# A change to a kernel

A Trainium2 kernel in raw Bass. Each change is traced through the code before it is run; then its result is given, and at the end why.

## The inputs

From the reference program:

~~~python
D_MODEL = 1024
BATCH = 1
SEQ = 512
DEPTH = 2
CHUNK = 64
N_EVEN = (DEPTH + 1) // 2
N_ODD = DEPTH // 2
LRU_WIDTH = 512
LRU_BLOCKS = 8
LRU_BLOCK = LRU_WIDTH // LRU_BLOCKS
LRU_CONV = 4
LRU_C = 8.0
SB_HEADS = 8
SB_HEAD_DIM = 64
SB_WIDTH = SB_HEADS * SB_HEAD_DIM
SB_QBLOCK = 128
EVEN_IN = 2 * LRU_WIDTH + 3 * SB_WIDTH
EVEN_MIX = LRU_WIDTH + SB_WIDTH
SW_HEADS = 16
SW_KV_HEADS = 4
SW_GROUPS = SW_HEADS // SW_KV_HEADS
SW_HEAD_DIM = 64
SW_WINDOW = 128
SW_WINDOW_CHUNKS = SW_WINDOW // CHUNK
ODD_IN = (SW_HEADS + 2 * SW_KV_HEADS) * SW_HEAD_DIM
ROPE_THETA = 10000.0
D_FF = 2816
FFN_CONV = 3
RMS_EPS = 1e-6
kernel_name = "hybrid_rglru_stickbreak_swa_convffn"
~~~

The reference program's inputs, by name, type and shape:

~~~text
x: float32 [1, 512, 1024]
positions: int32 [1, 512]
even_w_in: float32 [1, 1024, 2560]
even_conv_w: float32 [1, 4, 512]
even_conv_b: float32 [1, 512]
lru_w_a: float32 [1, 8, 64, 64]
lru_b_a: float32 [1, 8, 64]
lru_w_x: float32 [1, 8, 64, 64]
lru_b_x: float32 [1, 8, 64]
lru_lambda: float32 [1, 512]
even_w_out: float32 [1, 1024, 1024]
odd_w_qkv: float32 [1, 1024, 1536]
odd_sinks: float32 [1, 16]
odd_w_o: float32 [1, 1024, 1024]
ffn_w_up: float32 [2, 1024, 5632]
ffn_conv_w: float32 [2, 3, 5632]
ffn_conv_b: float32 [2, 5632]
ffn_w_down: float32 [2, 2816, 1024]
norm_mix_pre: float32 [2, 1024]
norm_mix_post: float32 [2, 1024]
norm_ffn_pre: float32 [2, 1024]
norm_ffn_post: float32 [2, 1024]
~~~

## The kernel

This version passes the check below. Parts that the changes do not touch are left out, as marked.

~~~python
from contextlib import ExitStack
import numpy as np
import concourse.bass as bass
from concourse import mybir
F32 = mybir.dt.float32
F32R = mybir.dt.float32r
BF16 = mybir.dt.bfloat16
I32 = mybir.dt.int32
ALU = mybir.AluOpType
ACT = mybir.ActivationFunctionType
AX = mybir.AxisListType
P = 128
T = 512
D = 1024
DT = D // P
TT = T // P
LRU = 512
LT = LRU // P
HD = 64
SB_HEADS = 8
F = 2816
FT = F // P
CHUNK = 64
NCH = T // CHUNK
KV = 4
# ... lines 26 to 28 left out
RING = 3
UK = 8
DOWN_K = [(0, 8), (8, 16), (16, FT)]
N_IN, N_OUT, N_UP, N_DOWN, N_QKV = 10, 4, FT, 4 * len(DOWN_K), 6
U_IN = 0
U_OUT = [N_IN, 0]
U_UP = [U_OUT[0] + N_OUT, 0]
U_DOWN = [U_UP[0] + N_UP, 0]
U_QKV = U_DOWN[0] + N_DOWN
U_OUT[1] = U_QKV + N_QKV
U_UP[1] = U_OUT[1] + N_OUT
# ... lines 40 to 46 stand in the diff
V_ROWSF = 4 * 2 * FT
def group_of(u):
    shift = 0
    for layer in range(2):
        if u >= U_DOWN[layer] + N_DOWN:
            shift += G_SHIFT
        elif u >= U_DOWN[layer]:
            return U_DOWN[layer] - shift + (u - U_DOWN[layer]) // len(DOWN_K)
    return u - shift
def dmas_of(u):
    for layer in range(2):
# ... lines 58 to 62 left out
def build(nc, io, out):
# ... lines 64 to 88 left out
    hx_hi = place("hx_hi", [P, DT, T], F32R)
    hx_lo = place("hx_lo", [P, DT, T], F32R)
    const = place("const", [P, 4 * P + 2], F32)
    ident, ones, tri, mask = (const[:, P * i:P * i + P] for i in range(4))
# ... lines 93 to 98 left out
    nlam = place("nlam", [P, LT], F32)
    plam = place("plam", [P, LT], F32)
# ... lines 101 to 108 left out
    sumsq = place("sumsq", [P, T], F32)
# ... lines 110 to 118 left out
    sq = [at(f"sq{b}", [P, T], F32, tmp0 + 2 * b * T * 4) for b in range(2)]
# ... lines 120 to 136 left out
    y_hi = inbig("y_hi", [P, DT, T], F32R)
    y_lo = inbig("y_lo", [P, DT, T], F32R)
    mix0 = big.at_
    assert start_end + 2 * LT * P * 4 <= mix0
    lru_a = at("lru_a", [P, LT, T], F32, big0 + LT * T * 4)
    lru_th = at("lru_th", [P, LT, T], F32, big0 + (DT + LT) * T * 4)
# ... lines 143 to 146 left out
    xc = inbig("xc", [P, LT, T], F32)
    gr = inbig("gr", [P, LT, T], F32)
    lru_r = inbig("lru_r", [P, LT, T], F32)
    lru_i = inbig("lru_i", [P, LT, T], F32)
    big.at_ = att0
    SPAN = sum(T - P * j for j in range(TT))
    OFF = [0, T, 2 * T, T + (T - P)]
    z_s = [inbig(f"z_s{b}", [P, SPAN], F32) for b in range(3)]
    sp_lo = [at(f"sp_lo{b}", [P, SPAN], F32R, big.at_ + b * SPAN * 4) for b in range(2)]
    sp = [inbig(f"sp{b}", [P, SPAN], F32) for b in range(2)]
    sp_hi = [inbig("sp_hi0", [P, SPAN], F32R), at("sp_hi1", [P, SPAN], F32R, tmp0)]
# ... lines 158 to 167 left out
    ps = es.enter_context(nc.psum_tensor("ps", [P, 8 * T], F32))
    def bank(b, n=1):
        return ps[:, T * b:T * (b + n)]
    def group_banks(g):
        return 2 * (g % 3)
# ... lines 173 to 176 left out
    w_hi_done, w_lo_done, unit_done, group_evac = (sem(n) for n in (
        "w_hi_done", "w_lo_done", "unit_done", "group_evac"))
    zeroed, consts_cast, vec_mm, vec_done, xt_mm, xt_copied = (sem(n) for n in (
        "zeroed", "consts_cast", "vec_mm", "vec_done", "xt_mm", "xt_copied"))
    hx_hi_done, hx_ready, post_t, x_new, m_copied = (sem(n) for n in (
        "hx_hi_done", "hx_ready", "post_t", "x_new", "m_copied"))
    sq_done, sum_done, ms_mm, std_done, rcol_done, diag_done, bc_mm, rbc_done = (sem(n) for n in (
        "sq_done", "sum_done", "ms_mm", "std_done", "rcol_done", "diag_done", "bc_mm", "rbc_done"))
    setup_v, setup_a = sem("setup_v"), sem("setup_a")
    xc_center, xc_tap, gate_mm, gate_act, lru_act, lru_dve = (sem(n) for n in (
        "xc_center", "xc_tap", "gate_mm", "gate_act", "lru_act", "lru_dve"))
    y_hi_done, y_ready = sem("y_hi_done"), sem("y_ready")
    z_mm, z_copied, abs_done, exp_done, ln_done, sp_done, sp_hi_done, sp_lo_done = (sem(n) for n in (
# ... lines 190 to 202 left out
    def ffn_vec(layer, what, j):
        return FFN_TAPS + V_ROWSF * layer + 2 * FT * what + j
    def gain(which, layer, i):
        c = 16 * which + 8 * layer + i
        return vec[:, c:c + 1]
    def col(c):
# ... lines 209 to 214 stand in the diff
        def slot_free(u, i=None, per=0):
            if i is not None:
                sp_.wait_ge(unit_done, i * per + (u - RING + 1))
            elif u >= RING:
                sp_.wait_ge(unit_done, u - RING + 1)
        def load(u, src, dst=None):
            s = u % RING
            sp_.dma_start(w_raw[s][:] if dst is None else dst, src).then_inc(w_loaded[s], 16)
# ... lines 223 to 227 left out
        def load_cols(u, w, c0):
            slot_free(u)
            load(u, cols(w, c0), whole(u % RING))
        w_in, w_qkv = io["even_w_in"][0], io["odd_w_qkv"][0]
# ... lines 232 to 268 left out
        for layer in range(2):
            if layer == 1:
                for j, c0 in enumerate((D, 0, 256)):
                    load_cols(U_QKV + j, w_qkv, c0)
                def swap(i):
                    for b in range(2):
                        sp_.wait_ge(rope_raw, 2 * i + b + 1)
# ... lines 276 to 299 stand in the diff
                for b in range(2):
                    load(u, cols(w_up, j * P + F * b, P), w_raw[u % RING][:, :, b, :])
            for j in range(2):
                load_up(U_UP[layer] + j, j)
            with sp_.Fori(0, 6) as i:
                for j in range(RING):
                    load_up(U_UP[layer] + 2 + j, i * RING + (2 + j), i)
# ... lines 307 to 309 left out
            with sp_.Fori(0, 4) as i:
                for c, (k0, k1) in enumerate(DOWN_K):
                    u = U_DOWN[layer] + c
                    slot_free(u, i, RING)
                    src = w_down[k0 * P:k1 * P, bass.ds(i * 256, 256)].rearrange("(k p) n -> p k n", p=P)
                    load(u, src, whole(u % RING, k1 - k0))
        ov = out[0].rearrange("(t p) d -> p t d", p=P)
        for i in range(DT):
            sp_.wait_ge(out_copied, i + 1)
            sp_.dma_start(ov[:, :, P * i:P * i + P], out_s[:, :, P * i:P * i + P]).then_inc(stored, 16)
        sp_.wait_ge(stored, 16 * DT)
    @block.gpsimd
    def _(pool):
# ... lines 323 to 336 stand in the diff
    def _(act):
        def split_hi(u, k=UK, i=None, per=RING, cnt=0):
            s = u % RING
            at_ = loaded_at(u)
            act.wait_ge(w_loaded[s], at_ if i is None else i * cnt + at_)
# ... lines 342 to 350 stand in the diff
            act.activation(std[:], bank(7)[:, 0:TT], ACT.Sqrt, scale=1.0 / D, bias=eps).then_inc(std_done, 1)
        eps = narrow[:, 9, 0:1]
        split_hi(0)
        act.wait_ge(vec_done, 1)
        for i in range(DT):
            act.wait_ge(xt_copied, i + 1)
            act.activation(hx_hi[:, i, :], x[:, i, :], ACT.Identity, scale=gain(0, 0, i)).then_inc(hx_hi_done, 1)
# ... lines 358 to 362 left out
        act.wait_ge(setup_v, 1)
        act.activation(narrow[:, 1, 0:LT], narrow[:, 0, 0:LT], ACT.Exp, scale=-1.0).then_inc(setup_a, 1)
        def sines():
            act.wait_ge(setup_v, 2)
            act.activation(sin_t[:], ang[:], ACT.Sin).then_inc(setup_a, 1)
            act.activation(cos_t[:], angc[:], ACT.Sin).then_inc(setup_a, 1)
        for u in range(N_IN):
            g = group_of(u)
            if u < 2:
                act.wait_ge(group_evac, g + 1)
                for b in range(2):
                    t = 2 * u + b
                    act.activation(xc[:, t, :], (ug, uv)[b][:], ACT.Identity, scale=col(V_CONV + 12 + t),
                                   bias=col(V_CONVB + t)).then_inc(xc_center, 1)
            if u + 2 >= 3:
# ... lines 378 to 400 stand in the diff
            if h >= 2:
                act.wait_ge(cum_mm, h - 1)
            act.activation(sp[b][:], z_s[h % 3][:], ACT.Abs).then_inc(abs_done, 1)
            act.wait_ge(abs_done, h + 1)
            act.activation(sp[b][:], sp[b][:], ACT.Exp, scale=-1.0).then_inc(exp_done, 1)
            act.wait_ge(exp_done, h + 1)
            act.activation(sp[b][:], sp[b][:], ACT.Ln, bias=1.0).then_inc(ln_done, 1)
        def sb_weights(h):
            act.wait_ge(t_done, h + 1)
            act.activation(z_s[h % 3][:], z_s[h % 3][:], ACT.Exp).then_inc(w_done, 1)
# ... lines 411 to 429 stand in the diff
            for i in range(DT):
                act.wait_ge(x_new, DT * bi + i + 1)
                act.activation(hx_hi[:, i, :], x[:, i, :], ACT.Identity, scale=gain(which, layer, i)).then_inc(hx_hi_done, 1)
                square(n + 1, i, x[:, i, :])
            split_hi(u + 2)
# ... lines 435 to 443 left out
        def m_squares(n, u, mp, b):
            if b == 0:
                act.wait_ge(m_copied, 4 * (n // 2) + mp + 1)
            else:
                act.wait_ge(group_evac, group_of(u) + 1)
            square(n, 2 * mp + b, m[:, 2 * mp + b, :])
        def ffn_up(layer, j, u, i=None):
            f = FT * layer + j
            g = group_of(u)
            act.wait_ge(scaled, f + 1)
            if i is not None or j or layer:
                act.wait_ge(prod_done, f)
            act.activation(cg[:], ug[:], ACT.Identity, scale=col(ffn_vec(layer, 2, j)), bias=col(ffn_vec(layer, 3, j))).then_inc(center, 1)
            act.wait_ge(group_evac, g + 1 if i is None else i * RING + (g + 1))
# ... lines 458 to 479 stand in the diff
                    u = U_DOWN[layer] + 3 * mp + c
                    if c == 2:
                        for b in range(2):
                            m_squares(4 * layer + 3, u, mp, b)
                    v = u + 2
                    if v < U_DOWN[layer] + N_DOWN:
                        k0, k1 = DOWN_K[(3 * mp + c + 2) % 3]
                        split_hi(v, k1 - k0)
                    elif v < N_UNITS:
                        split_hi(v)
        out_projection(0, 1)
# ... lines 491 to 499 stand in the diff
                for e in range(8):
                    if e == 0:
                        act.wait_ge(negm_done, c + 1)
                        if c >= 2:
                            act.wait_ge(pt_mm, 2 * (c - 1))
                    bk = bank(2 * (c % 2), 2).rearrange("p (e k) -> p e k", k=P)
                    act.activation(prob[c % 2][:, e, 0:kw], bk[:, e, 0:kw], ACT.Exp, bias=narrow[:, 4 * (c % 2), e:e + 1],
                                   accum_out=narrow[:, 4 * (c % 2) + 1, e:e + 1]).then_inc(p_done, 1)
                act.activation(narrow[:, 4 * (c % 2) + 2, 0:8], narrow[:, 4 * (c % 2) + 3, 0:8], ACT.Exp).then_inc(ex_done, 1)
# ... lines 509 to 527 left out
    def _(dve):
        def split_lo(u, k=UK, i=None):
            s = u % RING
            dve.wait_ge(w_hi_done, u + 1 if i is None else i * RING + (u + 1))
            dve.tensor_tensor(w_lo[s][:, 0:k], w_raw[s][:, 0:k], w_hi[s][:, 0:k], ALU.subtract).then_inc(w_lo_done, 1)
# ... lines 533 to 541 left out
        def spread(n):
            dve.wait_ge(bc_mm, n + 1)
            dve.tensor_copy(rbc[:], bank(6)).then_inc(rbc_done, 1)
# ... lines 545 to 590 left out
        def softplus_lambda():
# ... lines 592 to 603 left out
            step(dve.tensor_scalar(plam[:], q, 8.0, None, ALU.mult))
            dve.tensor_scalar(nlam[:], q, -8.0, None, ALU.mult).then_inc(setup_v, 1)
        def rotary_signs():
            dve.wait_ge(setup_a, 3)
            step(dve.tensor_scalar(sin_t[:], sin_t[:], rope_sign, None, ALU.mult))
            dve.wait_ge(sink_in, 16)
# ... lines 610 to 615 stand in the diff
            if u == 0:
                dve.wait_ge(rbc_done, 1)
            b0 = group_banks(g)
# ... lines 619 to 647 left out
            if u + 2 >= 3:
                split_lo(u + 2)
            if u == 2:
                rotary_angles()
# ... lines 652 to 674 stand in the diff
                dve.wait_ge(av_mm, h - 2)
            dve.tensor_copy(z_s[h % 3][:], bank(0, 3)[:, 0:SPAN]).then_inc(z_copied, 1)
        def sb_t(h):
            dve.wait_ge(cum_mm, h + 1)
            dve.tensor_tensor(z_s[h % 3][:], z_s[h % 3][:], bank(3, 3)[:, 0:SPAN], ALU.subtract).then_inc(t_done, 1)
        def sb_out(ti):
# ... lines 681 to 702 stand in the diff
            for b in range(2):
                dve.tensor_copy(m[:, 2 * mp + b, :], bank(pair + b)).then_inc(group_evac if b else m_copied, 1)
        def out_projection(layer, n):
            for j in range(N_OUT):
                u = U_OUT[layer] + j
                m_copy(n, u, j, group_banks(group_of(u)))
                if j > 0:
                    split_lo(u + 2)
        def residual(bi, n, which, layer, i):
            dve.scalar_tensor_tensor(out=m[:, i, :], in0=m[:, i, :], scalar=gain(which, layer, i), in1=bank(6),
                                     op0=ALU.mult, op1=ALU.mult).then_inc(post_t, 1)
            dve.wait_ge(post_t, DT * bi + i + 1)
            dve.tensor_tensor(x[:, i, :], x[:, i, :], m[:, i, :], ALU.add).then_inc(x_new, 1)
# ... lines 716 to 731 left out
        def ffn_up(layer, j, u, i=None):
            f = FT * layer + j
            g = group_of(u)
            b0 = group_banks(g)
            dve.wait_ge(unit_done, u + 1 if i is None else i * RING + (u + 1))
            if i is not None or j or layer:
                dve.wait_ge(tapped, 4 * f)
            dve.tensor_tensor(ug[:], bank(b0), rbc[:], ALU.mult).then_inc(scaled, 1)
            dve.tensor_tensor(uv[:], bank(b0 + 1), rbc[:], ALU.mult).then_inc(group_evac, 1)
            for s in (1, 2):
                for b, (src, dst) in enumerate(((ug, cg), (uv, cv))):
                    if s == 1:
                        dve.wait_ge(center, 2 * f + b + 1)
                    else:
# ... lines 746 to 768 stand in the diff
                    u = U_DOWN[layer] + 3 * mp + c
                    if c == 2:
                        m_copy(4 * layer + 3, u, mp, group_banks(group_of(u)))
# ... lines 772 to 781 left out
        def rope_finish(i, unit_):
            for b in range(2):
                dve.wait_ge(rope_sw[b], 64 * (i + 1))
                dve.tensor_tensor(rsw[b][:], rsw[b][:], sin_t[:], ALU.mult).then_inc(rope_mul, 1)
                dve.tensor_tensor(rp[b][:], rp[b][:], cos_t[:], ALU.mult).then_inc(rope_mul, 1)
            for b in range(2):
                dve.wait_ge(rope_mul, 4 * i + 2 * b + 2)
                if unit_ == "k":
                    for h in range(2):
                        hh = slice(HD * h, HD * h + HD)
                        dve.tensor_tensor(kr[hh, 2 * b + h, :], rp[b][hh, :], rsw[b][hh, :], ALU.add).then_inc(rope_done, 1)
# ... lines 793 to 799 stand in the diff
            b0 = group_banks(group_of(u))
            if last is not None:
# ... lines 802 to 808 stand in the diff
                dve.wait_ge(group_evac, group_of(u) + 1)
                dve.tensor_copy(narrow[:, 8, 0:1], rcol[:, 0:1]).then_inc(v_raw, 1)
            else:
                i, dst = pairs[k]
                dve.wait_ge(rope_done, 2 * i + 2) if i else None
                for b in range(2):
                    if k == 0:
                        dve.tensor_tensor(rp[b][:], bank(b0 + b), rbc[:], ALU.mult).then_inc(rope_raw, 1)
                    else:
                        dve.scalar_tensor_tensor(out=rp[b][:], in0=bank(b0 + b), scalar=SCALE, in1=rbc[:], op0=ALU.mult, op1=ALU.mult).then_inc(rope_raw, 1)
# ... lines 819 to 827 stand in the diff
            dve.wait_ge(s_mm, c + 1)
            bk = bank(2 * (c % 2), 2).rearrange("p (e k) -> p e k", k=P)
            if c >= 2:
                dve.wait_ge(ex_done, c - 1)
            dve.tensor_reduce(narrow[:, o, 0:8], bk[:, :, 0:kw], AX.X, ALU.max).then_inc(smax_done, 1)
            dve.wait_ge(smax_done, c + 1)
            dve.tensor_tensor(narrow[:, o, 0:8], narrow[:, o, 0:8], sink[:], ALU.max).then_inc(sw_step, 1)
            dve.wait_ge(sw_step, 4 * c + 1)
            dve.tensor_tensor(narrow[:, o + 3, 0:8], sink[:], narrow[:, o, 0:8], ALU.subtract).then_inc(sw_step, 1)
            dve.tensor_scalar(narrow[:, o, 0:8], narrow[:, o, 0:8], -1.0, None, ALU.mult).then_inc(negm_done, 1)
        def sw_norm(c):
            kw = HD if c == 0 else P
            o = 4 * (c % 2)
            dve.wait_ge(ex_done, c + 1)
            dve.tensor_tensor(narrow[:, o + 1, 0:8], narrow[:, o + 1, 0:8], narrow[:, o + 2, 0:8], ALU.add).then_inc(sw_step, 1)
            dve.wait_ge(sw_step, 4 * c + 3)
            dve.reciprocal(narrow[:, o + 1, 0:8], narrow[:, o + 1, 0:8]).then_inc(sw_step, 1)
            dve.wait_ge(sw_step, 4 * c + 4)
            pr = prob[c % 2][:, :, 0:kw]
            dve.tensor_tensor(pr, pr, narrow[:, o + 1, 0:8].unsqueeze(2).broadcast_to([P, 8, kw]), ALU.mult).then_inc(pn_done, 1)
        def sw_lo(c):
# ... lines 849 to 862 stand in the diff
        inverse_rms(7)
        dve.wait_ge(bc_mm, 8)
        for i in range(DT):
            residual(3, 7, 3, 1, i)
            if i:
                o = i - 1
                dve.wait_ge(out_mm, o + 1)
                dve.tensor_copy(out_s[:, :, P * o:P * o + P], bank(o % 4).rearrange("p (t c) -> p t c", c=P)).then_inc(out_copied, 1)
        o = DT - 1
        dve.wait_ge(out_mm, o + 1)
        dve.tensor_copy(out_s[:, :, P * o:P * o + P], bank(o % 4).rearrange("p (t c) -> p t c", c=P)).then_inc(out_copied, 1)
    @block.tensor
    def _(pe):
        def three(dst, s_hi, s_lo, r_hi, r_lo, first, last):
            pe.matmul(dst, s_hi, r_hi, start=first, stop=False)
            pe.matmul(dst, s_hi, r_lo, start=False, stop=False)
            return pe.matmul(dst, s_lo, r_hi, start=False, stop=last)
        def unit_ready(u, i=None):
            pe.wait_ge(w_lo_done, u + 1 if i is None else i * RING + (u + 1))
        def banks_free(g, i=None):
            if i is not None:
                pe.wait_ge(group_evac, i * RING + (g - 2))
            elif g >= 3:
                pe.wait_ge(group_evac, g - 2)
        def weights(u, k, b):
            s = u % RING
            return w_hi[s][:, k, b, :], w_lo[s][:, k, b, :]
        def columns(u, ks, src, b0, k_first=0, k_last=UK - 1, koff=0):
            for b in range(2):
                for k in ks:
                    last = three(bank(b0 + b), *weights(u, k, b), src[0][:, k + koff, :], src[1][:, k + koff, :],
                                 k + koff == k_first, k + koff == k_last)
            return last
        def tokens(u, b0):
            s = u % RING
            for t in range(TT):
                dst = ps[:, T * b0 + 256 * t:T * b0 + 256 * t + 256]
                tt = slice(P * t, P * t + P)
                for k in range(UK):
                    r = [w[s][:, k].rearrange("p b n -> p (b n)") for w in (w_hi, w_lo)]
                    last = three(dst, hx_hi[:, k, tt], hx_lo[:, k, tt], r[0], r[1], k == 0, k == UK - 1)
            return last
        hx = (hx_hi, hx_lo)
# ... lines 906 to 916 stand in the diff
            pe.matmul(bank(6), ones, diag[:].rearrange("p t c -> p (t c)"), start=True, stop=True).then_inc(bc_mm, 1)
        def first_two(u, ready, fill=None):
            for j in range(2):
                banks_free(group_of(u + j))
                unit_ready(u + j)
            for k in range(UK):
                ready(k)
                if fill is not None:
                    fill(k)
                for j in range(2):
                    b0 = group_banks(group_of(u + j))
                    src = y if u in U_OUT else hx
                    last = None
                    for b in range(2):
                        last = three(bank(b0 + b), *weights(u + j, k, b), src[0][:, k, :], src[1][:, k, :], k == 0, k == UK - 1)
                    if k == UK - 1:
                        last.then_inc(unit_done, 1)
        def unit(u, src, i=None):
# ... lines 935 to 941 left out
        for r, n in enumerate([V_ROWS0] + [4 * FT] * 4):
            last = pe.transpose(bank(5)[:, c:c + n], vrow[0:n, r, :], ident[0:n, 0:n])
            c += n
        last.then_inc(vec_mm, 1)
        def turn(i):
            pe.wait_ge(x_loaded[i // 2], 16)
            if i >= 2:
                pe.wait_ge(xt_copied, i - 1)
            for t in range(TT):
                last = pe.transpose(bank(6 + i % 2)[:, P * t:P * t + P], x_in[:, t, P * i:P * i + P], ident)
# ... lines 952 to 978 stand in the diff
                pe.wait_ge(xc_tap, 6 * (t // 2 + 1))
                for b in range(2):
                    if t:
                        pe.wait_ge(gate_act, 2 * t - 1 + b)
                    pe.matmul(bank(6 + b), gate_w[:, b, t, :], xc[:, t, :], start=True, stop=True).then_inc(gate_mm, 1)
        def sb_z(h):
            hh = slice(HD * (h % 2), HD * (h % 2) + HD)
            if h:
                pe.wait_ge(z_copied, h)
            for j in range(TT):
                dst = ps[:, OFF[j]:OFF[j] + T - P * j]
                pe.matmul(dst, kT[hh, h // 2, P * j:P * j + P], qT[hh, h // 2, P * j:T], start=True, stop=False)
                last = pe.matmul(dst[:, 0:P], ident_b[:], mask_b[:], start=False, stop=True)
            last.then_inc(z_mm, 1)
        def sb_cum(h):
# ... lines 994 to 996 left out
            for j in range(TT):
                for jj in range(j, TT):
                    n = T - P * jj
                    dst = ps[:, 3 * T + OFF[j] + P * (jj - j):3 * T + OFF[j] + P * (jj - j) + n]
                    for part in (sp_hi[h % 2], sp_lo[h % 2]):
                        last = pe.matmul(dst, (tri_r if jj == j else ones_r)[:], part[:, OFF[jj]:OFF[jj] + n],
                                         start=(jj == j and part is sp_hi[h % 2]), stop=(jj == TT - 1 and part is not sp_hi[h % 2]))
            last.then_inc(cum_mm, 1)
        def sb_av(h):
            ti, hh = h // 2, h % 2
            pe.wait_ge(w_done, h + 1)
            if ti >= 2 and hh == 0:
                pe.wait_ge(y_ready, 1 + ti - 1)
            for j in range(TT):
                n = T - P * j
                last = pe.matmul(bank(6 + ti % 2)[HD * hh:HD * hh + HD, P * j:T], v0[:, j, HD * h:HD * h + HD],
                                 z_s[h % 3][:, OFF[j]:OFF[j] + n], start=(j == 0), stop=(j == TT - 1))
            last.then_inc(av_mm, 1)
        pe.wait_ge(group_evac, N_IN)
        pe.wait_ge(consts_cast, 1)
        sb_z(0)
# ... lines 1018 to 1044 stand in the diff
            for j in range(2, N_OUT):
                unit(U_OUT[layer] + j, y)
        def ffn(layer, bi):
# ... lines 1048 to 1055 stand in the diff
                    unit(u0 + 2 + j, hx, i=i)
            for j in range(20, FT):
                unit(u0 + j, hx)
            g_up = group_of(U_DOWN[layer])
            for mp in range(4):
                b0 = group_banks(g_up + mp)
                banks_free(g_up + mp)
                for c, (k0, k1) in enumerate(DOWN_K):
                    u = U_DOWN[layer] + 3 * mp + c
                    unit_ready(u)
                    pe.wait_ge(g_ready, FT * layer + k1)
                    columns(u, range(k1 - k0), gg, b0, k_last=FT - 1, koff=k0).then_inc(unit_done, 1)
# ... lines 1068 to 1077 stand in the diff
            else:
                unit(u, hx)
        def sw_scores(c):
            if c >= 2:
                pe.wait_ge(ex_done, c - 1)
            kw = HD if c == 0 else P
            k0 = 0 if c == 0 else CHUNK * (c - 1)
            for e in range(8):
                kv, hh = e % KV, slice(HD * (e // KV), HD * (e // KV) + HD)
                dst = ps[:, T * 2 * (c % 2) + P * e:T * 2 * (c % 2) + P * e + kw]
                last = pe.matmul(dst, qr[hh, kv, c].rearrange("p g t -> p (g t)"), kr[hh, kv, k0:k0 + kw], start=True, stop=True)
            last.then_inc(s_mm, 1)
        def sw_turn(c):
# ... lines 1091 to 1094 left out
            for e in range(8):
                last = pe.transpose(ps[0:kw, T * 4 + P * e:T * 4 + P * e + P], prob[c % 2][:, e, 0:kw], ident)
                if e % 4 == 3:
                    last.then_inc(pt_mm, 1)
        def sw_values(c):
            pe.wait_ge(pt_copied, 2 * (c + 1))
            if c:
                pe.wait_ge(y_ready, 1 + LT + c)
            kw = HD if c == 0 else P
            v = v1[0:HD, 0] if c == 0 else (v1[:, (c - 1) // 2] if c % 2 else v1s[:, c // 2])
            for e in range(8):
                kv, h = e % KV, e // KV
                dst = bank(6)[HD * h:HD * h + HD, P * kv:P * kv + P]
                last = pe.matmul(dst, v[:, HD * kv:HD * kv + HD], probT[c % 2][0:kw, e, :], start=True, stop=True)
            last.then_inc(o_mm, 1)
        pe.wait_ge(group_evac, group_of(U_QKV + N_QKV))
        pe.wait_ge(rope_done, 12)
# ... lines 1112 to 1121 stand in the diff
        mean_square(7)
        spread(7)
        for i in range(DT):
            pe.wait_ge(x_new, 3 * DT + i + 1)
            if i >= 4:
                pe.wait_ge(out_copied, i - 3)
            for t in range(TT):
                last = pe.transpose(bank(i % 4)[:, P * t:P * t + P], x[:, i, P * t:P * t + P], ident)
            last.then_inc(out_mm, 1)
# ... lines 1131 to 1145 left out
def kernel(**inputs):
# ... lines 1147 to 1149 left out
    arrays, io = {}, {}
    for name in _INS + ["consts"]:
        a = _consts() if name == "consts" else np.ascontiguousarray(inputs[name])
        arrays[f"in_{name}"] = a
        io[name] = nc.dram_tensor(f"in_{name}", a.shape, mybir.dt.from_np(a.dtype), kind="ExternalInput").ap()
# ... lines 1155 to 1158 left out
~~~

## The check

Each version is built for the chip and then run in the instruction-level simulator with its race detector on. The run must end, and the outputs must be finite and agree with the reference within bounds. A version can fail by a data race, a semaphore race, a deadlock, NaN or inf, wrong values, a read of memory that it has not written, or a refusal by the build. The simulator fills memory that was never written with NaN and refuses most reads of bytes that still belong to an earlier tile. The race detector takes semaphore waits and drains, with what follows from them, as order. Queue order serves between TensorE's matmuls and transposes, except in the row-tile case below; on another engine it does not order a compute instruction's write after an earlier compute instruction's read, whatever the distance. It also counts as data races, when nothing orders them, two engines on one PSUM bank and 32-partition quadrant, reads included; two matmuls from different row tiles of one tiling mode into one bank and quadrant; and two Pool instructions in which different Q7 cores both read or both write the same 16 partitions, the cores being counted from each operand's start partition. A wait on an engine's compute instruction covers its earlier compute instructions. Most reads of SBUF or PSUM bytes last written under another tensor's name are refused, padding included.

## Change 1, to the kernel above

~~~diff
--- before.py
+++ after.py
@@ -40,7 +40,7 @@
 U_DOWN[1] = U_UP[1] + N_UP
 N_UNITS = U_DOWN[1] + N_DOWN
 G_SHIFT = N_DOWN - 4
-MIX_U = [U_IN, U_QKV]
+N_SUMS = DT - 3
 V_CONV = 64
 V_CONVB, V_BA, V_BX, V_LAM = V_CONV + 16, V_CONV + 20, V_CONV + 24, V_CONV + 28
 V_ROWS0 = V_LAM + 4
@@ -209,6 +209,8 @@
         return vec[:, bass.ds(c, 1)] if not isinstance(c, int) else vec[:, c:c + 1]
     def tile_(t, i):
         return t[:, bass.ds(i, 1), :].rearrange("p a t -> p (a t)") if not isinstance(i, int) else t[:, i, :]
+    def split_at(layer, u):
+        return {0: u + 3, 1: u + 3, 2: None}.get(u - U_UP[layer], u + 2)
     block = es.enter_context(nc.Block())
     @block.sync
     def _(sp_):
@@ -276,24 +278,25 @@
                         for a in range(4):
                             c = a ^ 1
                             sp_.dma_start(rsw[b][32 * a:32 * a + 32, :], rp[b][32 * c:32 * c + 32, :]).then_inc(rope_sw[b], 16)
+                load_cols(U_QKV + 3, w_qkv, 512)
                 swap(0)
-                load_cols(U_QKV + 3, w_qkv, D + KV * HD)
+                load_cols(U_QKV + 4, w_qkv, 768)
                 swap(1)
-                load_cols(U_QKV + 4, w_qkv, 512)
+                load_cols(U_QKV + 5, w_qkv, D + KV * HD)
                 swap(2)
-                load_cols(U_QKV + 5, w_qkv, 768)
                 sp_.wait_ge(rope_done, 4)
                 for kv in range(KV):
                     a, b = 64 * (kv % 2), 64 * (1 - kv % 2)
                     sp_.dma_start(kr[b:b + 64, kv, :], kr[a:a + 64, kv, :]).then_inc(k_copied, 16)
+                for i in range(3, 5):
+                    load_cols(U_OUT[layer] + i - 3, io["odd_w_o"][0], 256 * (i - 3))
+                    swap(i)
                 sp_.wait_ge(v_raw, 4)
                 sp_.dma_start(v1s[0:64, 1:TT, :], v1[64:128, 0:TT - 1, :]).then_inc(v_shift, 16)
                 sp_.dma_start(v1s[64:128, 1:TT, :], v1[0:64, 1:TT, :]).then_inc(v_shift, 16)
             w_o = (io["even_w_out"], io["odd_w_o"])[layer][0]
-            for j in range(N_OUT):
+            for j in range(2 * layer, N_OUT):
                 load_cols(U_OUT[layer] + j, w_o, 256 * j)
-                if layer == 1 and j < 2:
-                    swap(3 + j)
             w_up = io["ffn_w_up"][layer]
             def load_up(u, j, i=None):
                 slot_free(u, i, RING)
@@ -323,14 +326,14 @@
         pool.memset(vrow[:], 0.0).then_inc(zeroed, 1)
         pool.memset(gate_w[:], 0.0).then_inc(zeroed, 1)
         for n in range(8):
-            for i in range(1, DT):
+            for i in range(1, N_SUMS + 1):
                 pool.wait_ge(sq_done, DT * n + i + 1)
                 if i == 1:
                     if n:
                         pool.wait_ge(ms_mm, n)
                     ins = pool.tensor_tensor(sumsq[:], sq[0][:], sq[1][:], ALU.add)
                 else:
-                    pool.wait_ge(sum_done, (DT - 1) * n + i - 1)
+                    pool.wait_ge(sum_done, N_SUMS * n + i - 1)
                     ins = pool.tensor_tensor(sumsq[:], sumsq[:], sq[i % 2][:], ALU.add)
                 ins.then_inc(sum_done, 1)
     @block.scalar
@@ -342,9 +345,9 @@
             act.activation(w_hi[s][:, 0:k], w_raw[s][:, 0:k], ACT.Copy).then_inc(w_hi_done, 1)
         def square(n, i, src):
             if i >= 2:
-                act.wait_ge(sum_done, (DT - 1) * n + max(1, i - 2))
+                act.wait_ge(sum_done, N_SUMS * n + max(1, i - 2))
             elif n:
-                act.wait_ge(sum_done, (DT - 1) * n - (1 - i))
+                act.wait_ge(ms_mm, n)
             act.activation(sq[i % 2][:], src, ACT.Square).then_inc(sq_done, 1)
         def root(n):
             act.wait_ge(ms_mm, n + 1)
@@ -378,23 +381,26 @@
                 split_hi(u + 2)
             if u == 2:
                 sines()
-            if 4 <= u < 8:
-                t = u - 4
+            if 2 <= u < 6:
+                t = u - 2
                 for b, (dst, bias) in enumerate(((lru_r, V_BA), (lru_i, V_BX))):
                     act.wait_ge(gate_mm, 2 * t + b + 1)
                     act.activation(dst[:, t, :], bank(6 + b), ACT.Sigmoid, bias=col(bias + t)).then_inc(gate_act, 1)
-        act.wait_ge(setup_v, 3)
-        act.wait_ge(gate_act, 2 * LT)
-        for t in range(LT):
-            act.activation(lru_a[:, t, :], lru_r[:, t, :], ACT.Exp, scale=nlam[:, t:t + 1]).then_inc(lru_act, 1)
-        for t in range(LT):
-            act.activation(lru_th[:, t, :], lru_r[:, t, :], ACT.Tanh, scale=plam[:, t:t + 1]).then_inc(lru_act, 1)
-        act.wait_ge(lru_dve, 3)
-        act.activation(lru_r[:], lru_r[:], ACT.Sqrt).then_inc(lru_act, 1)
-        act.activation(gr[:], gr[:], ACT.Gelu_apprx_tanh).then_inc(lru_act, 1)
-        act.wait_ge(lru_dve, 4 + LT + 1)
-        act.activation(y_hi[:, 0:LT, :], lru_r[:], ACT.Copy).then_inc(y_hi_done, 1)
-        act.preload_act_table_set("natural_log_exp_and_others")
+            if u == 5:
+                act.wait_ge(setup_v, 3)
+                act.wait_ge(gate_act, 2 * LT)
+                for t in range(LT):
+                    act.activation(lru_a[:, t, :], lru_r[:, t, :], ACT.Exp, scale=nlam[:, t:t + 1]).then_inc(lru_act, 1)
+                for t in range(LT):
+                    act.activation(lru_th[:, t, :], lru_r[:, t, :], ACT.Tanh, scale=plam[:, t:t + 1]).then_inc(lru_act, 1)
+            if u == 6:
+                act.wait_ge(lru_dve, 3)
+                act.activation(lru_r[:], lru_r[:], ACT.Sqrt).then_inc(lru_act, 1)
+                act.activation(gr[:], gr[:], ACT.Gelu_apprx_tanh).then_inc(lru_act, 1)
+                act.preload_act_table_set("natural_log_exp_and_others")
+            if u == 7:
+                act.wait_ge(lru_dve, 4 + LT + 1)
+                act.activation(y_hi[:, 0:LT, :], lru_r[:], ACT.Copy).then_inc(y_hi_done, 1)
         def sb_softplus(h):
             b = h % 2
             act.wait_ge(z_copied, h + 1)
@@ -411,19 +417,22 @@
         def sb_out(ti):
             act.wait_ge(av_mm, 2 * ti + 2)
             act.activation(y_hi[:, LT + ti, :], bank(6 + ti % 2), ACT.Copy).then_inc(y_hi_done, 1)
-        sb_softplus(0)
-        for h in range(SB_HEADS):
+        def sb_hi(h):
             act.wait_ge(sp_done, h + 1)
             act.activation(sp_hi[h % 2][:], sp[h % 2][:], ACT.Copy).then_inc(sp_hi_done, 1)
-            if h >= 1:
-                sb_weights(h - 1)
+        sb_softplus(0)
+        sb_hi(0)
+        sb_softplus(1)
+        for h in range(SB_HEADS):
             if h + 1 < SB_HEADS:
-                sb_softplus(h + 1)
+                sb_hi(h + 1)
+            sb_weights(h)
+            if h >= 2 and h % 2 == 0:
+                sb_out(h // 2 - 1)
             if h == 1:
                 split_hi(U_OUT[0] + 2)
-            if h >= 3 and h % 2 == 1:
-                sb_out((h - 3) // 2)
-        sb_weights(SB_HEADS - 1)
+            if h + 2 < SB_HEADS:
+                sb_softplus(h + 2)
         sb_out(SB_HEADS // 2 - 1)
         def boundary(bi, n, which, layer, u):
             root(n)
@@ -458,22 +467,20 @@
             if i is not None or j or layer:
                 act.wait_ge(g_ready, f)
             act.activation(cv[:], uv[:], ACT.Identity, scale=col(ffn_vec(layer, 2, j + FT)), bias=col(ffn_vec(layer, 3, j + FT))).then_inc(center, 1)
-            v = u + 2
-            if i is not None:
+            v = split_at(layer, u)
+            if v is not None:
                 split_hi(v, i=i, cnt=32)
-            elif v != U_UP[layer] + 2:
-                split_hi(v)
             act.wait_ge(tapped, 4 * f + 3)
             act.activation(cg[:], cg[:], ACT.Gelu_apprx_tanh).then_inc(gelu_done, 1)
             act.wait_ge(prod_done, f + 1)
             act.activation(tile_(g_hi, j), cv[:], ACT.Copy).then_inc(g_hi_done, 1)
         def ffn(layer):
-            for j in range(2):
+            for j in range(3):
                 ffn_up(layer, j, U_UP[layer] + j)
-            with act.Fori(0, 6) as i:
+            with act.Fori(0, 5) as i:
                 for j in range(RING):
-                    ffn_up(layer, i * RING + (2 + j), U_UP[layer] + 2 + j, i)
-            for j in range(20, FT):
+                    ffn_up(layer, i * RING + (3 + j), U_UP[layer] + 3 + j, i)
+            for j in range(18, FT):
                 ffn_up(layer, j, U_UP[layer] + j)
             for mp in range(4):
                 for c in range(3):
@@ -491,9 +498,9 @@
         boundary(0, 1, 2, 0, U_UP[0])
         ffn(0)
         boundary(1, 3, 0, 1, U_QKV)
-        for u in range(U_QKV, U_QKV + N_QKV):
-            if u > U_QKV:
-                split_hi(u + 2)
+        for k in range(N_QKV):
+            if k != 2:
+                split_hi(U_QKV + k + (3 if k < 2 else 2))
         for c in range(NCH + 1):
             if c < NCH:
                 kw = HD if c == 0 else P
@@ -610,6 +617,23 @@
             v = sink_row[:].rearrange("p (k g h) -> p g k h", g=2, h=2)
             for g in range(2):
                 step(dve.tensor_copy(sink[64 * g:64 * g + 64, :].rearrange("p (h k) -> p k h", h=2), v[64 * g:64 * g + 64, g]))
+        def lru_inputs():
+            dve.wait_ge(gate_act, 2 * LT)
+            dve.tensor_tensor(lru_i[:], lru_i[:], xc[:], ALU.mult).then_inc(lru_dve, 1)
+            dve.wait_ge(lru_act, 2 * LT)
+            dve.tensor_tensor(lru_r[:], lru_a[:], lru_a[:], ALU.mult).then_inc(lru_dve, 1)
+            dve.wait_ge(lru_dve, 2)
+            dve.scalar_tensor_tensor(out=lru_r[:], in0=lru_r[:], scalar=1.0, in1=lru_th[:], op0=ALU.add, op1=ALU.mult).then_inc(lru_dve, 1)
+        def lru_scan():
+            dve.wait_ge(lru_act, 2 * LT + 1)
+            dve.tensor_tensor(lru_i[:], lru_i[:], lru_r[:], ALU.mult).then_inc(lru_dve, 1)
+            dve.wait_ge(lru_dve, 4)
+            for t in range(LT):
+                dve.tensor_tensor_scan(out=xc[:, t, :], data0=lru_a[:, t, :], data1=lru_i[:, t, :], initial=0.0,
+                                       op0=ALU.mult, op1=ALU.add).then_inc(lru_dve, 1)
+            dve.wait_ge(lru_act, 2 * LT + 2)
+            dve.wait_ge(lru_dve, 4 + LT)
+            dve.tensor_tensor(lru_r[:], xc[:], gr[:], ALU.mult).then_inc(lru_dve, 1)
         for u in range(N_IN):
             g = group_of(u)
             dve.wait_ge(unit_done, u + 1)
@@ -652,23 +676,13 @@
                 softplus_lambda()
             if u == 3:
                 rotary_signs()
-        dve.wait_ge(lru_act, 2 * LT)
-        dve.tensor_tensor(lru_r[:], lru_a[:], lru_a[:], ALU.mult).then_inc(lru_dve, 1)
-        dve.tensor_tensor(lru_i[:], lru_i[:], xc[:], ALU.mult).then_inc(lru_dve, 1)
-        dve.wait_ge(lru_dve, 1)
-        dve.scalar_tensor_tensor(out=lru_r[:], in0=lru_r[:], scalar=1.0, in1=lru_th[:], op0=ALU.add, op1=ALU.mult).then_inc(lru_dve, 1)
-        dve.wait_ge(lru_act, 2 * LT + 1)
-        dve.wait_ge(lru_dve, 2)
-        dve.tensor_tensor(lru_i[:], lru_i[:], lru_r[:], ALU.mult).then_inc(lru_dve, 1)
-        dve.wait_ge(lru_dve, 4)
-        for t in range(LT):
-            dve.tensor_tensor_scan(out=xc[:, t, :], data0=lru_a[:, t, :], data1=lru_i[:, t, :], initial=0.0,
-                                   op0=ALU.mult, op1=ALU.add).then_inc(lru_dve, 1)
-        dve.wait_ge(lru_act, 2 * LT + 2)
-        dve.wait_ge(lru_dve, 4 + LT)
-        dve.tensor_tensor(lru_r[:], xc[:], gr[:], ALU.mult).then_inc(lru_dve, 1)
-        dve.wait_ge(y_hi_done, 1)
-        dve.tensor_tensor(y_lo[:, 0:LT, :], lru_r[:], y_hi[:, 0:LT, :], ALU.subtract).then_inc(y_ready, 1)
+            if u == 5:
+                lru_inputs()
+            if u == 6:
+                lru_scan()
+            if u == 7:
+                dve.wait_ge(y_hi_done, 1)
+                dve.tensor_tensor(y_lo[:, 0:LT, :], lru_r[:], y_hi[:, 0:LT, :], ALU.subtract).then_inc(y_ready, 1)
         def sb_z(h):
             dve.wait_ge(z_mm, h + 1)
             if h >= 3:
@@ -681,22 +695,28 @@
             dve.wait_ge(y_hi_done, 1 + ti + 1)
             dve.tensor_tensor(y_lo[:, LT + ti, :], bank(6 + ti % 2), y_hi[:, LT + ti, :], ALU.subtract).then_inc(y_ready, 1)
         dve.wait_ge(y_ready, 1)
+        def sb_softplus(h):
+            dve.wait_ge(ln_done, h + 1)
+            dve.scalar_tensor_tensor(out=sp[h % 2][:], in0=z_s[h % 3][:], scalar=0.0, in1=sp[h % 2][:], op0=ALU.max, op1=ALU.add).then_inc(sp_done, 1)
+        def sb_lo(h):
+            dve.wait_ge(sp_hi_done, h + 1)
+            dve.tensor_tensor(sp_lo[h % 2][:], sp[h % 2][:], sp_hi[h % 2][:], ALU.subtract).then_inc(sp_lo_done, 1)
         sb_z(0)
+        sb_z(1)
+        sb_softplus(0)
+        sb_lo(0)
         for h in range(SB_HEADS):
-            b = h % 2
-            dve.wait_ge(ln_done, h + 1)
-            dve.scalar_tensor_tensor(out=sp[b][:], in0=z_s[h % 3][:], scalar=0.0, in1=sp[b][:], op0=ALU.max, op1=ALU.add).then_inc(sp_done, 1)
-            if h >= 1:
-                sb_t(h - 1)
             if h + 1 < SB_HEADS:
-                sb_z(h + 1)
-            dve.wait_ge(sp_hi_done, h + 1)
-            dve.tensor_tensor(sp_lo[b][:], sp[b][:], sp_hi[b][:], ALU.subtract).then_inc(sp_lo_done, 1)
+                sb_softplus(h + 1)
+            sb_t(h)
+            if h + 1 < SB_HEADS:
+                sb_lo(h + 1)
+            if h + 2 < SB_HEADS:
+                sb_z(h + 2)
+            if h >= 2 and h % 2 == 0:
+                sb_out(h // 2 - 1)
             if h == 1:
                 split_lo(U_OUT[0] + 2)
-            if h >= 3 and h % 2 == 1:
-                sb_out((h - 3) // 2)
-        sb_t(SB_HEADS - 1)
         sb_out(SB_HEADS // 2 - 1)
         def m_copy(n, u, mp, pair):
             dve.wait_ge(unit_done, u + 1)
@@ -746,23 +766,21 @@
                         dve.wait_ge(tapped, 4 * f + b + 1)
                     dve.scalar_tensor_tensor(out=dst[:, s:], in0=src[:, 0:T - s], scalar=col(ffn_vec(layer, 2 - s, j + FT * b)),
                                              in1=dst[:, s:], op0=ALU.mult, op1=ALU.add).then_inc(tapped, 1)
-            v = u + 2
-            if i is not None:
+            v = split_at(layer, u)
+            if v is not None:
                 split_lo(v, i=i)
-            elif v != U_UP[layer] + 2:
-                split_lo(v)
             dve.wait_ge(gelu_done, f + 1)
             dve.wait_ge(tapped, 4 * f + 4)
             dve.tensor_tensor(cv[:], cg[:], cv[:], ALU.mult).then_inc(prod_done, 1)
             dve.wait_ge(g_hi_done, f + 1)
             dve.tensor_tensor(tile_(g_lo, j), cv[:], tile_(g_hi, j), ALU.subtract).then_inc(g_ready, 1)
         def ffn(layer):
-            for j in range(2):
+            for j in range(3):
                 ffn_up(layer, j, U_UP[layer] + j)
-            with dve.Fori(0, 6) as i:
+            with dve.Fori(0, 5) as i:
                 for j in range(RING):
-                    ffn_up(layer, i * RING + (2 + j), U_UP[layer] + 2 + j, i)
-            for j in range(20, FT):
+                    ffn_up(layer, i * RING + (3 + j), U_UP[layer] + 3 + j, i)
+            for j in range(18, FT):
                 ffn_up(layer, j, U_UP[layer] + j)
             for mp in range(4):
                 for c in range(3):
@@ -793,7 +811,7 @@
                 else:
                     chunks = [t[b][:].rearrange("p (c t) -> p c t", t=CHUNK) for t in (rp, rsw)]
                     dve.tensor_tensor(qr[:, unit_, :, b, :], chunks[0], chunks[1], ALU.add).then_inc(rope_done, 1)
-        pairs = {0: (0, "k"), 1: (1, 0), 2: (2, 1), 4: (3, 2), 5: (4, 3)}
+        pairs = {0: (0, "k"), 1: (1, 0), 2: (2, 1), 3: (3, 2), 4: (4, 3)}
         last = None
         for k in range(N_QKV):
             u = U_QKV + k
@@ -802,7 +820,7 @@
                 rope_finish(*last)
                 last = None
             dve.wait_ge(unit_done, u + 1)
-            if k == 3:
+            if k == N_QKV - 1:
                 for t in range(TT):
                     c = T * b0 + 256 * t
                     dve.tensor_scalar(v1[:, t, :], ps[:, c:c + 256], rcol[:, t:t + 1], None, ALU.mult).then_inc(v_raw if t < TT - 1 else group_evac, 1)
@@ -819,9 +837,8 @@
                 dve.wait_ge(rope_raw, 2 * i + 2)
                 dve.tensor_copy(narrow[:, 8, 0:1], rcol[:, 0:1]).then_inc(group_evac, 1)
                 last = pairs[k]
-            if k > 0:
-                split_lo(u + 2)
-        rope_finish(*last)
+            if k != 2:
+                split_lo(u + (3 if k < 2 else 2))
         def sw_max(c):
             kw = HD if c == 0 else P
             o = 4 * (c % 2)
@@ -849,14 +866,16 @@
             dve.wait_ge(y_hi_done, 1 + LT + c + 1)
             ys = slice(CHUNK * c, CHUNK * c + CHUNK)
             dve.tensor_tensor(y_lo[:, :, ys], bank(6).rearrange("p (k t) -> p k t", t=CHUNK), y_hi[:, :, ys], ALU.subtract).then_inc(y_ready, 1)
-        for c in range(NCH + 1):
-            if c < NCH:
-                sw_max(c)
-                if c == 1:
-                    split_lo(U_OUT[1] + 2)
-                sw_norm(c)
+        sw_max(0)
+        for c in range(NCH):
+            sw_norm(c)
+            if c + 1 < NCH:
+                sw_max(c + 1)
+            if c == 1:
+                split_lo(U_OUT[1] + 2)
             if c >= 1:
                 sw_lo(c - 1)
+        sw_lo(NCH - 1)
         out_projection(1, 5)
         boundary(2, 5, (1, 1), (2, 1), U_UP[1])
         ffn(1)
@@ -906,11 +925,13 @@
         y = (y_hi, y_lo)
         gg = (g_hi, g_lo)
         def mean_square(n):
-            pe.wait_ge(sum_done, (DT - 1) * (n + 1))
             if n:
                 pe.wait_ge(std_done, n)
+            pe.wait_ge(sum_done, N_SUMS * (n + 1))
+            pe.wait_ge(sq_done, DT * (n + 1))
             for t in range(TT):
-                last = pe.matmul(bank(7)[:, t:t + 1], sumsq[:, P * t:P * t + P], ones[:, 0:1], start=True, stop=True)
+                for src in (sumsq, *sq):
+                    last = pe.matmul(bank(7)[:, t:t + 1], src[:, P * t:P * t + P], ones[:, 0:1], start=src is sumsq, stop=src is sq[1])
             last.then_inc(ms_mm, 1)
         def spread(n):
             pe.wait_ge(diag_done, n + 1)
@@ -952,27 +973,25 @@
             last.then_inc(xt_mm, 1)
         turn(0)
         turn(1)
-        first_two(U_IN, lambda k: pe.wait_ge(hx_ready, k + 1), fill=lambda k: turn(k + 2) if k + 2 < DT else None)
-        mean_square(0)
-        unit_ready(2)
+        def fill_start(k):
+            if k + 2 < DT:
+                turn(k + 2)
+            if k == DT - 1:
+                pe.wait_ge(xt_copied, DT)
+                mean_square(0)
+        first_two(U_IN, lambda k: pe.wait_ge(hx_ready, k + 1), fill=fill_start)
+        spread(0)
         pe.wait_ge(vec_done, 1)
-        for b in range(2):
-            for k in range(UK):
-                last = three(bank(group_banks(2) + b), *weights(2, k, b), hx_hi[:, k, :], hx_lo[:, k, :], k == 0, k == UK - 1)
-            if b == 0:
-                pe.wait_ge(xt_copied, DT)
-                spread(0)
-        last.then_inc(unit_done, 1)
         pe.wait_ge(gates_in, 64)
-        for u in range(3, N_IN):
+        for u in range(2, N_IN):
             if u < 8:
                 unit(u, hx)
             else:
                 banks_free(group_of(u))
                 unit_ready(u)
                 tokens(u, group_banks(group_of(u))).then_inc(unit_done, 1)
-            if 4 <= u < 8:
-                t = u - 4
+            if 2 <= u < 6:
+                t = u - 2
                 if t == 0:
                     pe.wait_ge(rbc_done, 1)
                     pe.wait_ge(std_done, 1)
@@ -1018,27 +1037,16 @@
         sb_z(1)
         pe.wait_ge(gate_act, 2 * LT)
         for h in range(SB_HEADS):
-            if h >= 1:
-                sb_av(h - 1)
-            if 1 <= h and h + 1 < SB_HEADS:
-                sb_z(h + 1)
             sb_cum(h)
-        sb_av(SB_HEADS - 1)
+            if h + 2 < SB_HEADS:
+                sb_z(h + 2)
+            sb_av(h)
         def boundary(n, bi, u):
             mean_square(n)
             spread(n)
-            first_two(u, lambda k: pe.wait_ge(hx_ready, DT * (bi + 1) + k + 1))
-            mean_square(n + 1)
-        def third_unit(n, u):
-            g = group_of(u)
-            banks_free(g)
-            unit_ready(u)
-            for b in range(2):
-                for k in range(UK):
-                    last = three(bank(group_banks(g) + b), *weights(u, k, b), hx_hi[:, k, :], hx_lo[:, k, :], k == 0, k == UK - 1)
-                if b == 0:
-                    spread(n)
-            last.then_inc(unit_done, 1)
+            first_two(u, lambda k: pe.wait_ge(hx_ready, DT * (bi + 1) + k + 1),
+                      fill=lambda k: mean_square(n + 1) if k == DT - 1 else None)
+            spread(n + 1)
         def out_projection(layer):
             first_two(U_OUT[layer], (lambda k: pe.wait_ge(y_ready, 1 if k < LT else k - LT + 2)) if layer == 0 else
                       (lambda k: pe.wait_ge(y_ready, 1 + LT + NCH)))
@@ -1048,8 +1056,7 @@
             u0 = U_UP[layer]
             n = 4 * layer + 1
             boundary(n, bi, u0)
-            third_unit(n + 1, u0 + 2)
-            for j in range(3, 5):
+            for j in range(2, 5):
                 unit(u0 + j, hx)
             with pe.Fori(1, 6) as i:
                 for j in range(RING):
@@ -1068,10 +1075,9 @@
         out_projection(0)
         ffn(0, 0)
         boundary(3, 1, U_QKV)
-        third_unit(4, U_QKV + 2)
-        for k in range(3, N_QKV):
+        for k in range(2, N_QKV):
             u = U_QKV + k
-            if k == 3:
+            if k == N_QKV - 1:
                 banks_free(group_of(u))
                 unit_ready(u)
                 tokens(u, group_banks(group_of(u))).then_inc(unit_done, 1)
@@ -1112,10 +1118,11 @@
         pe.wait_ge(k_copied, 64)
         pe.wait_ge(v_shift, 32)
         sw_scores(0)
+        sw_scores(1)
         for c in range(NCH):
-            if c + 1 < NCH:
-                sw_scores(c + 1)
             sw_turn(c)
+            if c + 2 < NCH:
+                sw_scores(c + 2)
             sw_values(c)
         out_projection(1)
         ffn(1, 2)
~~~

### Trace

1. The diff, in order.
 - `MIX_U` is replaced by `N_SUMS = 5`; `split_at` is new.
 - SP: QKV loads reordered with V last; `swap(3)` and `swap(4)` move; U_OUT[1] units 0 and 1 load earlier.
 - Pool: 5 sums instead of 7 per `n`. ACT `square`: waits rescaled, and `ms_mm` for i<2.
 - ACT and DVE: gates at u=2..5, LRU at u=5..7, stick-breaking (sb) pipeline one head deeper, FFN loop 5 trips, QKV split offsets.
 - DVE: `pairs`, V at k=5, sliding-window (sw) order.
 - PE: `mean_square` sums three sources; fill at k=7; spread before the third unit; gates, sb and sw order.

2. Sums. Pool i=1..5 covers squares 0..5 and leaves squares 6 and 7 in `sq[0]` and `sq[1]`. `square` i=6 waits 5n+4 (the add of square 4), and i=7 waits 5n+5 (the add of square 5). PE waits `sum_done` 5(n+1) and `sq_done` 8(n+1), then reads all three. Does the next square overwrite them too soon? For i<2 it waits `ms_mm >= n`, the increment of `mean_square(n-1)`; Pool does the same before rewriting `sumsq`.

3. Bank 7. Each column t runs three matmuls, start only on the first. The Trainium skill's PSUM page says a `first_mm` clears bits, not data, so the start for t=1 leaves finished column 0 intact. Its old reader `root(n-1)` is behind `std_done >= n`; for n=0, `xt_copied` 8 covers the transposes, and for n=1, `y_ready` 5 in `out_projection(0)` covers the `sb_out` readers. `first_two(U_IN)` accumulates in banks 0..3, so the fill does not touch it.

4. Aliases of `sq`. `sp_hi1` sits at `tmp0`, over both buffers. It is written by ACT in `sb_hi(1)`, after `root(0)` waited `ms_mm` 1. Layer writes such as `ug` follow `unit_done`, and `mean_square(n+1)` is issued before that unit's last matmul. Placement lines are left out, but this order holds for DVE writers gated by `unit_done`.

5. Gates. At u=2, PE issues unit 2 first (`unit_done` 3), then t=0 with `xc_tap` 6, which DVE's u=0 gives. ACT u=2 does `split_hi(4)`, then `sines` waiting `setup_v` 2; DVE u=2 needs `unit_done` 3 and `w_hi_done` 5. So there is no cycle. t=2 at u=4 wants `xc_tap` 12, from u=1. Banks 6 and 7: t=0 waits `rbc_done` and `std_done`; t=1 waits `gate_act` 1 and 2.

6. LRU counts. ACT u=5: `setup_v` 3, `gate_act` 8, then `lru_act` 8. DVE u=5: lru_dve 1 (`lru_i`), 2 (square), wait 2, 3. ACT u=6 splits unit 8 before waiting 3, then `lru_act` 9 and 10. DVE u=6: 4, scans 5..8, product 9. ACT u=7 waits 4+4+1 = 9. `split_lo(8)` and `split_lo(9)` find their high halves issued before ACT blocks. `lru_i` is multiplied before the old `lru_r` square; the operands are disjoint.

7. LRU aliasing. `lru_a` and `lru_th` lie below `mix0`, the startup area. Are all startup readers finished when ACT writes them at u=5? PE gate reads are behind `gate_act` 8. ACT's `sines` precede its Sigmoids, so its own wait for `gate_act` 8 covers them, and `setup_v` 3 covers DVE through `softplus_lambda`. DVE's `rotary_signs` at u=3 is not covered: unit 5 needs `group_evac` 3 and `w_lo_done` 6, both before it. It reads `sink_row`, `sin_t` and `rope_sign`. `sin_t` is needed in layer 1; where `sink_row` lies is left out. No printed line puts it under `lru_a` or `lru_th`, so this stays a residual risk.

8. Stick-breaking. PE order is z0, z1, cum0, z2, av0, cum1, z3, av1. Does cum(h) overwrite banks 3..5 before `sb_t(h-1)` reads them? av(h-1) waits `w_done` h, which follows `t_done` h. `sp_lo` shares addresses with `sp`; ACT `sb_softplus(h)` waits `cum_mm` h-1, the reader of head h-2, and that also frees `sp_hi`. `z_s[h%3]` waits `av_mm` h-2. Trip h=0: `sb_hi(1)` needs `sp_done` 2, DVE's first operation in the loop; `sb_weights(0)` needs `t_done` 1, DVE's second. Head 3 at h=1 needs `z_mm` 4 and `av_mm` 1, both reachable.

9. `sb_out`. h=2,4,6 give ti=0,1,2, and ti=3 follows. av(4) waits `y_ready` 2 and av(6) waits 3, produced at DVE h=2 and h=4. DVE's bank read follows `y_hi_done`, so the two readers do not collide.

10. FFN splits. The boundary splits U+2. j=0 gives U+3, j=1 gives U+4, j=2 none, j=3 gives U+5. The loop covers j=3..17 (5×3) and splits 5..19; the tail j=18..21 splits 20, 21, then two down units of k=8. `i*3 + (v+1)` and `i*32` match. U+3 reuses U's slot, whose load waits `unit_done` U+1, and `first_two` has completed it. Both engines agree in order.

11. Spread before the third unit. `diag_done` depends on `root(n+1)` and DVE, not on unit U+2. Bank 6's residual reads precede that diag on DVE.

12. QKV. Columns D, 0, 256, 512, 768, D+256 match `pairs` and V at k=5. DVE k=0 splits U+3, loaded before `swap(0)`. k=1 splits U+4, loaded after `swap(0)`, whose `rope_raw` 2 exists. k=3 splits U+5 (load needs `unit_done` U+3); k=4 splits U+6 (needs U+4); k=5 splits U+7 (needs U+5). `rope_finish(4)` at k=5 waits `swap(4)`, which needs `rope_raw` 10 from k=4. SP's `v_raw` wait comes after it, so no cycle. `rope_done` ends at 4+8 = 12. Rewriting `rp` follows `rope_sw` of the previous pair, so its DMA read is over.

13. Sliding window. scores(c+2) waits `ex_done` c+1, so bank pair c%2 has been read. DVE order max0, norm0, max1, norm1 keeps `sw_step` at 2, 4, 6, 8. Middle trip c=3: max(4) needs `s_mm` 5, issued by PE after turn(2), and `ex_done` 3. lo(2) needs `y_hi_done` from ACT trip 3, whose exponentials need negm 4, made on DVE trip 2. values(3) waits lo(2). Last: `sw_lo(7)` follows the loop. `narrow` reuse is behind `ex_done` and `pt_mm`.

14. Weighing. Every printed count closes. The riskiest new access is PE reading `sq[0]` and `sq[1]` directly, closed by `act.wait_ge(ms_mm, n)` and the `sq_done` wait. The one unresolved order is ACT's u=5 writes against `rotary_signs`; it would be a data race only if hidden placement overlaps. The forecast is a pass.

Verdict before the run: it passes the check (chance of passing: 78 in 100).

### Result

The version passed the check.

## Why change 1 passed

A near version deadlocked:

~~~text
DeadlockException: Deadlock detected!
simulate(): machine quiescent with 7 timeline(s) still parked — deadlock:
  Core 0: ACT waits for SP, SP waits for PE, PE waits for DVE, DVE waits for ACT.
  The program has branches, so an instruction said to be still to come may never run.
  Core 0: ACT is stuck at I-1058 (Activation, kernel.py:345): w_loaded0 (Sem109) is 320 and must be >= 336. SP I-264 (DMACopy, kernel.py:224) adds 16 on each pass of its loop, and SP is stuck in that loop at I-7474; 9 more instructions would add to it.
[cut]
~~~

From that version to this one:

~~~diff
--- before.py
+++ after.py
@@ -478,8 +478,8 @@
             for j in range(3):
                 ffn_up(layer, j, U_UP[layer] + j)
-            with act.Fori(0, 6) as i:
+            with act.Fori(0, 5) as i:
                 for j in range(RING):
                     ffn_up(layer, i * RING + (3 + j), U_UP[layer] + 3 + j, i)
-            for j in range(21, FT):
+            for j in range(18, FT):
                 ffn_up(layer, j, U_UP[layer] + j)
             for mp in range(4):
@@ -778,8 +778,8 @@
             for j in range(3):
                 ffn_up(layer, j, U_UP[layer] + j)
-            with dve.Fori(0, 6) as i:
+            with dve.Fori(0, 5) as i:
                 for j in range(RING):
                     ffn_up(layer, i * RING + (3 + j), U_UP[layer] + 3 + j, i)
-            for j in range(21, FT):
+            for j in range(18, FT):
                 ffn_up(layer, j, U_UP[layer] + j)
             for mp in range(4):
~~~

The place where the near version broke is the ACT weight split in `ffn`, where `split_hi(v, i=i, cnt=32)` waits for `i * cnt + at_`. That formula, from the code, holds only while every unit split in the loop brings 32 per slot turn. An up unit does: SP loads it with two DMAs of 16. A down unit is one `load(...)`, so it brings 16.

`with act.Fori(0, 5)` runs j=3..17 and splits U+5 to U+19, all up units. The tail from j=18 splits U+20 to U+23 without `i`, so it waits for `loaded_at(v)` alone. U+22 and U+23 are the down units.

The near version ran six trips, so j=20 split U+22 inside the loop. In layer 0, U is 14 and that unit is 36, slot 0. The wait was `loaded_at(21)` + 5×32 = 176 + 160 = 336. Units 0, 3, 6, 9, 12 give 80, units 15 to 33 give 7×32 = 224, and unit 36 gives 16: 320. The message prints exactly "is 320 and must be >= 336".

SP could not add the missing 16, since its next load into a slot waited on PE, PE on DVE's low half, and DVE on ACT. The bodies of `loaded_at` and `dmas_of` are left out, but the printed numbers agree with this count.

The trace in hindsight. The forecast was right. Step 10 decided it: it found that the loop "splits 5..19" and that the tail takes the two down units. It said that `i*32` matches without giving the reason, which is two DMAs per up unit against one per down unit. That boundary is where the near version hung, and step 14 named the `sq` reads as the riskiest place instead.

Steps 5, 7 and 11 leaned on left-out DVE lines, and step 10 on the unprinted `loaded_at`. The pass settles step 7's doubt for the simulator: its detector reported no race between the early LRU writes and `rotary_signs`. A run on the chip is not run.

To carry over. When a change moves the bounds of a loop whose semaphore wait grows by a fixed amount per trip, check that the last unit waited for in the last trip still brings that amount, here two DMAs of 16 rather than one.
